# A change to a kernel

A Trainium2 kernel in raw Bass. Each change is traced through the code before it is run; then its result is given, and at the end why.

## The inputs

From the reference program:

~~~python
D_MODEL = 1024
BATCH = 1
SEQ = 512
DEPTH = 2
DEC_BATCH = 1
DEC_SEQ = 32
PAST_LEN = 1024
CHUNK = 64
N_EVEN = (DEPTH + 1) // 2
N_ODD = DEPTH // 2
D_A = D_MODEL // 2
D_B = D_MODEL // 2
CONV_A_WIDTH = 31
POOL_WINDOWS = (2, 4, 8, 16)
N_POOL_GROUPS = len(POOL_WINDOWS)
D_POOL_GROUP = D_B // N_POOL_GROUPS
POOL_BUF = max(POOL_WINDOWS) - 1
D_IN_EVEN = 2 * D_A + D_B
D_C = D_MODEL
CONV_C_WIDTH = 3
PEER_HEADS = 8
PEER_NKEYS = 128
PEER_EXPERTS = PEER_NKEYS * PEER_NKEYS
PEER_TOPK = 16
PEER_DQ = 256
PEER_DHALF = PEER_DQ // 2
PEER_BLOCK = 128
N_MOD = 6
EPS = 1e-6
kernel_name = 'hybrid_conv_pool_peer_stream_step'
~~~

The reference program's inputs, by name, type and shape:

~~~text
x_prompt: float32 [1, 512, 1024]
x_sample: float32 [1, 32, 1024]
state_conv_a: float32 [1, 1, 30, 512]
state_pool_b: float32 [1, 1, 15, 512]
state_conv_c: float32 [1, 1, 2, 1024]
c_prompt: float32 [1, 1024]
c_sample: float32 [1, 1024]
norm_mix_g: float32 [2, 1024]
norm_ffn_g: float32 [2, 1024]
w_ada: float32 [2, 1024, 6144]
b_ada: float32 [2, 6144]
w_in_even: float32 [1, 1024, 1536]
dw_a: float32 [1, 31, 512]
db_a: float32 [1, 512]
ln_a_g: float32 [1, 512]
ln_a_b: float32 [1, 512]
w_pool: float32 [1, 4, 128, 128]
pool_scale: float32 [1, 512]
w_out_even: float32 [1, 1024, 1024]
w_in_odd: float32 [1, 1024, 3072]
dw_c: float32 [1, 3, 1024]
w_out_odd: float32 [1, 1024, 1024]
peer_wq: float32 [2, 1024, 2048]
peer_k1: float32 [2, 8, 128, 128]
peer_k2: float32 [2, 8, 128, 128]
peer_u: float32 [2, 16384, 1024]
peer_v: float32 [2, 16384, 1024]
final_g: float32 [1024]
~~~

## The kernel

This version passes the check below. Parts that the changes do not touch are left out, as marked.

~~~python
from contextlib import ExitStack, contextmanager
import numpy as np
import concourse.bass as bass
from concourse import mybir
ALU = mybir.AluOpType
ACT = mybir.ActivationFunctionType
AX = mybir.AxisListType
F32 = mybir.dt.float32
F16 = mybir.dt.float16
U32 = mybir.dt.uint32
P = 128
D = 1024
KD = D // P
LAYERS = 2
NP_, NS_ = 512, 32
T = NP_ + NS_
# ... lines 17 to 19 left out
KA = DA // P
# ... lines 21 to 23 left out
HEADS, NKEYS, TOPK = 8, 128, 16
# ... lines 25 to 29 left out
PAIRS = 4
U_SCALE, W_SCALE = 32.0, 16.0
GROUPS = NKEYS // 4
BODIES = GROUPS // 2
AHEAD = GROUPS
SUB = 8
# ... lines 36 to 47 stand in the diff
EARLY = 4
FIRST_SLOTS = (0, 2, 1, 3)
# ... lines 50 to 57 left out
ODD_ORDER = (2, 3, 4, 5, 0, 1)
EA_PAD, EB_PAD, EC_PAD = WA - 1, PB, WC - 1
EA_W, EB_W, EC_W = T + 2 * EA_PAD, T + 2 * EB_PAD, T + 2 * EC_PAD
# ... lines 61 to 71 left out
    def at(self, ahead=0):
# ... lines 73 to 92 left out
class Walk:
# ... lines 94 to 97 left out
        (self.act if reader == "act" else self.dve).n += n
        return self.use.n - 1
# ... lines 100 to 111 stand in the diff
    for tile in ROUTE:
        for i in range(SPAN[tile]):
            for j in range(4):
                block[m, j] = n
# ... lines 116 to 133 left out
TURN_NO = {_t: ROUTE.index(_t) + 1 for _t in ROUTE}
# ... lines 135 to 147 left out
def place(u):
    return PAIR_OF[u]
# ... lines 150 to 166 left out
FIRST_USES = POOL_AT + KA + 1
def _schedule():
    use = act = 0
    pairs = [u % (PAIRS - 1) for u in range(FIRST_USES)]
# ... lines 171 to 197 left out
def build(nc, xT, vectors, state_a, state_b, state_c, w_pool, keys, whole_w, split_w, U, V,
          out_y, out_ap, out_as, out_bp, out_bs, out_cp, out_cs, gates_dram, act_dram, x_dram):
    with ExitStack() as ctx:
        def sb(name, shape, dt=F32):
            return ctx.enter_context(nc.sbuf_tensor(name, shape, dt))
        def sem(name):
            return ctx.enter_context(nc.semaphore(name))
        X = sb("X", [P, KD, T])
        H = sb("H", [P, KD, T])
        ACCF = sb("ACC", [P, KD * T])
        ACC = ACCF[:, :].rearrange("p (k t) -> p k t", k=KD)
# ... lines 209 to 214 left out
        ident = sb("ident", [P, P])
        iota = sb("iota", [P, TOPK])
        pairs = sb("pairs", [P, P, 2], F16)
        mod = sb("mod", [P, LAYERS, 6 * KD, 2])
        scale = sb("scale", [P, LAYERS, 2, KD, 2])
        stat = sb("stat", [P, 3, T])
# ... lines 221 to 227 stand in the diff
            v = arena[:, at:at + n]
            if dt is not F32:
                v = v.bitcast(dt)
            names = "abcd"[:len(shape)]
            if len(shape) > 1:
                sizes = {k: s for k, s in zip(names, shape)}
                v = v.rearrange(f"p ({' '.join(names)}) -> p {' '.join(names)}", **sizes)
            return v
# ... lines 236 to 244 left out
        EA = part(0, KA, EA_W)
        EB = part(2416, KA, EB_W)
        CONV = part(4712, KA, EB_W)
# ... lines 248 to 250 left out
        PT = part(12448, 2, KA, EB_W)
        ada_at = [part(7008, SLOT), part(12448, SLOT), ring[:, 1, :], ring[:, 3, :],
                  H[:, :, :].rearrange("p k t -> p (k t)")[:, 0:SLOT], ring[:, 1, :], ring[:, 0, :]]
        taps = [home[:, i * P:(i + 1) * P] for home, n in (
            (part(17040, 8 * P), 8), (early[:, 1464:1464 + 4 * P], 4), (part(11104, 2 * P), 2), (taps_home, 2)) for i in range(n)]
        BG = part(0, KD, T)
# ... lines 257 to 268 stand in the diff
        ZT = part(8704 + QBUF * T, 4, NKEYS)
        QS = part(8704 + QBUF * T + 4 * NKEYS, NQ, NS_)
        V16 = arena[:, 14848:15872].rearrange("p (t h j k) -> p t h j k", t=4, h=HEADS, j=2)
        V5 = part(15872, 2, 2, TOPK)
# ... lines 273 to 289 left out
        GG = small[:, 400:528].rearrange("p (h k) -> p h k", h=HEADS)
        P8 = small[:, 528:656].bitcast(U32).rearrange("p (h k) -> p h k", h=HEADS)
        KEYS = small[:, 656:912].rearrange("p (j n) -> p j n", j=2)
        stage = ACCF[:, 0:4096].rearrange("p (s g t e) -> p s g t e", s=2, g=BODIES, t=BATCH)
        HM = [a.bitcast(F16).rearrange("p (s k t) -> p s k t", s=2, k=KD) for a in (ACCF[:, :], part(8768, KD * T))]
        X16 = X[:, :, :].rearrange("p k t -> p (k t)").bitcast(F16).rearrange("p (k n) -> p k n", k=KD)
        def h16(k, h, s):
# ... lines 297 to 305 stand in the diff
        vec_in, x_in, state_in, pool_in, keys_in = (sem(x) for x in "vec_in x_in state_in pool_in keys_in".split())
        mm_done = sem("mm_done")
        act_read = sem("act_read")
        dve_read = sem("dve_read")
        consts_made, pads_made, c_in = sem("consts_made"), sem("pads_made"), sem("c_in")
        ada_in = [sem(f"ada_in{i}") for i in range(7)]
        early_high, early_split = sem("early_high"), sem("early_split")
        rows_done, rows_read, turn_done, turn_read = (sem(x) for x in "rows_done rows_read turn_done turn_read".split())
        pooled, z_made, z_high = sem("pooled"), sem("z_made"), sem("z_high")
        c_sigmoid, cact_ready, mod_ready = sem("c_sigmoid"), sem("cact_ready"), sem("mod_ready")
        sq_ready, std_ready, xn_ready, h_ready = (sem(x) for x in "sq_ready std_ready xn_ready h_ready".split())
        glu_ready, conv_ready, centered, ln_sig, z_ready = (
            sem(x) for x in "glu_ready conv_ready centered ln_sig z_ready".split())
        shifted, exped, gates_ready = sem("shifted"), sem("exped"), sem("gates_ready")
        hot_ready, keys_found = sem("hot_ready"), sem("keys_found")
        g_written = [sem(f"g_written{i}") for i in range(2)]
        raw_in = [sem(f"raw_in{i}") for i in range(2)]
        high_made = [sem(f"high_made{i}") for i in range(2)]
        split = [sem(f"split{i}") for i in range(2)]
        act_stored = [sem(f"act_stored{i}") for i in range(2)]
        act_in = [sem(f"act_in{i}") for i in range(2)]
        x_stored, x_back = sem("x_stored"), sem("x_back")
        hm_high, hm_split = sem("hm_high"), sem("hm_split")
        h_high, h_split, wf_ready, w_high = sem("h_high"), sem("h_split"), sem("wf_ready"), sem("w_high")
# ... lines 330 to 336 stand in the diff
        g_in, w_ready = sem("g_in"), sem("w_ready")
        dve_step, pool_step, y_ready, y_out, state_out = (sem(x) for x in "dve_step pool_step y_ready y_out state_out".split())
        SEG = ((0, NP_, 0), (NP_, T, 1))
        mod_at = {"sh1": 0, "sc1": 1, "g1": 2, "sh2": 3, "sc2": 4, "g2": 5}
        CONSTS = 5
        MID = NP_ // 2
        COLS = (slice(0, MID), slice(MID, T))
        HALF_SEG = (((0, MID, 0),), ((MID, NP_, 0), (NP_, T, 1)))
        PASSES = ((0, 0), (0, 1), (1, 0))
        def ps(u, n=T):
            return PS[:, place(u), 0:n]
        def ps_row(u):
            return PS[:, place(u), AT_PS:AT_PS + T]
# ... lines 350 to 356 stand in the diff
            def load_ada(s):
                i, before = ada_buffer(s)
                if before is not None:
                    sp.wait_ge(rows_done, before + 1)
                sp.dma_start(ada_at[i], whole_w[s]).then_inc(ada_in[i], 16)
            def load_raw(lane, src, n):
                if n is not None:
                    sp.wait_ge(split[lane], n)
                sp.dma_start(raw[lane], src).then_inc(raw_in[lane], 16)
            def group_of(source, l, group):
                return source[l, group] if isinstance(group, int) else \
                    source[l, bass.ds(group, 1)].rearrange("o p n -> (o p) n")
# ... lines 369 to 375 stand in the diff
                        if n == 2:
                            load_raw(0, split_w[0], None)
                        load_ada(s)
                    sp.wait_ge(rows_done, FIRST_SLOTS.index(1) + 1)
# ... lines 380 to 383 left out
                    sp.wait_ge(hm_split, KD)
                    load_ada(EARLY + 2)
                    sp.wait_ge(split[1], 1)
# ... lines 387 to 401 left out
                else:
                    for i in range(IN_SLOTS[1] + 4):
                        if i < IN_SLOTS[1]:
                            src = split_w[7 + ODD_ORDER[i]]
                        elif i < IN_SLOTS[1] + 2:
                            src = whole_w[2 * ADA_SLOTS + 2 + i - IN_SLOTS[1]]
                        else:
                            src = split_w[7 + i - 2]
                        load_raw(i % 2, src, BEFORE[0][i % 2] + GROUPS + i // 2)
                    q_slot = 7 + IN_SLOTS[1] + 2
                sp.dma_start(keyT[:, :, :], keys[l]).then_inc(keys_in, 16)
                for h in range(2):
                    sp.wait_ge(dve_read, RESIDUAL[l][h])
                    sp.dma_start(x_dram.rearrange("p (k t) -> p k t", k=KD)[:, :, COLS[h]], X[:, :, COLS[h]]).then_inc(x_stored, 16)
                for lane in range(2):
# ... lines 417 to 422 stand in the diff
                    load_raw(lane, ahead_of, BEFORE[l][lane] + m // 2 + 1)
                def store_act(m):
                    sp.wait_ge(act_read, U_ACT[l] + BLOCK_AT[m, 3] + 1)
                    sp.dma_start(act_dram[:, m, :], ahead[:, m % 2, :, :].rearrange("p j t -> p (j t)")).then_inc(
                        act_stored[m % 2], 16)
# ... lines 428 to 434 stand in the diff
                    for i in range(SPAN[tile]):
                        u_turn(m)
# ... lines 437 to 442 left out
                for m in range(GROUPS - 2, GROUPS):
                    u_turn(m)
                    if m == GROUPS - 2:
                        for s in range(2):
                            sp.wait_ge(g_written[s], 16 * (l + 1) * NBATCH // 2)
# ... lines 448 to 457 stand in the diff
                sp.wait_ge(mm_done, U_USE[l] + U_USES)
                sp.dma_start(X[:, :, :].rearrange("p k t -> p (k t)"), x_dram).then_inc(x_back, 16)
                def next_g(body):
# ... lines 461 to 479 stand in the diff
                v_turn(BODIES - 2)
            for h in range(2):
                for i in range(4):
                    sp.wait_ge(y_ready, KD * h + 2 * i + 2)
                    sp.dma_start(out_y[:, 2 * i:2 * i + 2, COLS[h]], H[:, 2 * i:2 * i + 2, COLS[h]]).then_inc(y_out, 16)
            sp.wait_ge(y_out, 16 * 8)
            sp.wait_ge(state_out, 16 * 6)
        @block.tensor
        def _(pe):
# ... lines 489 to 503 left out
            def project(u, i, h, ks, start, stop, ready=None):
                for k in ks:
                    if ready is not None:
                        ready(k)
                    for c in range(2):
                        at = k * 512 + (2 * i + c) % 4 * P
                        for n, (pw, ph) in enumerate(PASSES):
                            mm = pe.matmul(ps_pair(u, h)[:, c, :], parts[i // 2][:, pw, at:at + P], Z16[:, ph, k, COLS[h]],
# ... lines 512 to 602 left out
            def queries(l):
# ... lines 604 to 607 left out
                for c in range(4, NQ):
# ... lines 609 to 612 left out
                    for k in range(KD):
                        for n, (pw, ph) in enumerate(PASSES):
                            for half in range(2):
                                mm = pe.matmul(ps_row(u)[:, COLS[half]], parts[lane][:, pw, k * 512 + c % 4 * P:k * 512 + (c % 4 + 1) * P],
# ... lines 617 to 622 left out
            def scores(l, c):
                u = begin("act")
                pe.wait_ge(act_read, Q_ACT[l] + QUERY_AT[c] + 1)
                for t in range(4):
                    mm = pe.matmul(PS[:, place(u), t * P:(t + 1) * P], QT[:, c % QBUF, t * P:(t + 1) * P], keyT[:, c, :],
                                   start=True, stop=True)
                mm.then_inc(mm_done, 1)
            def sample_scores(l):
                u = begin("act")
                pe.wait_ge(act_read, Q_ACT[l] + QUERY_AT[NQ - 1] + 1)
                for x in range(4):
                    for g in range(4):
                        c, at = 4 * g + x, g * NS_
# ... lines 636 to 647 stand in the diff
                for k in range(KD):
                    for n, (pu, ph) in enumerate(PASSES):
                        for half in range(2):
# ... lines 651 to 663 stand in the diff
                    b, e = 4 * half + i // 2, i % 2
                    for n in range(2):
                        mm = pe.matmul(ps(u, 1024)[:, i * P:(i + 1) * P], E2[:, buf, b, :, e], G1[:, buf, n, b, :, e],
                                       start=(n == 0), stop=(n == 1))
                mm.then_inc(mm_done, 1)
            def expert_chunk(lane, grp, c, halves, first=False, last=False):
                i = c // 2
                for j in range(4):
                    if c == 0 and 0 in halves:
                        pe.wait_ge(w_ready, wts.at(j + 1))
# ... lines 674 to 680 stand in the diff
            def v_group(lane, first=False):
                pe.wait_ge(split[lane], lanes[lane].at(1))
                for c in range(KD):
                    mm = expert_chunk(lane, lane, c, range(2), first)
                mm.then_inc(v_done, 1)
                wts.n += 4
                lanes[lane].n += 1
            def last_v_group(l):
                split_ready(1)
                def pair(i, h):
                    u = w.take("dve")
                    for c in range(2):
                        mm = expert_chunk(1, 1, 2 * i + c, (h,), last=True)
                    mm.then_inc(mm_done, 1)
                    last[place(u)] = ("dve", w.dve.at())
                for i in range(4):
# ... lines 697 to 703 stand in the diff
                    half_sums(2 * l + 1, 1, begin("dve"))
                wts.n += 4
            for l in range(LAYERS):
                if l == 0:
# ... lines 708 to 712 left out
                    column_sums(begin("dve"), H, range(KD), KD, sq_ready, 1).then_inc(mm_done, 1)
# ... lines 714 to 759 left out
                    for n, k in enumerate((0, 1, 3, 2)):
# ... lines 761 to 764 left out
                        for a, b, s in SEG:
                            mm = pe.matmul(ps(u_sum)[:, a:b], ones[:, :], CONV[:, k, a + s * EA_PAD:b + s * EA_PAD],
# ... lines 767 to 781 left out
                else:
# ... lines 783 to 788 left out
                    for i in range(4):
                        if i % 2 == 0:
                            split_ready(i // 2)
                        project(begin("dve"), i, 0, range(KD), True, True,
                                lambda k: pe.wait_ge(z_ready, KA + k + 1)).then_inc(mm_done, 1)
# ... lines 794 to 796 left out
                for tile in ROUTE:
                    for i in range(SPAN[tile]):
                        lane = m % 2
                        pe.wait_ge(split[lane], lanes[lane].at(1))
# ... lines 801 to 807 stand in the diff
                                gate_step((FIRST_BATCH[tile] + s // 2) % 2, s % 2)
                        lanes[lane].n += 1
                        m += 1
                for m in range(GROUPS - 2, GROUPS):
                    lane = m % 2
                    pe.wait_ge(split[lane], lanes[lane].at(1))
# ... lines 814 to 823 left out
        def _(act):
            w, lanes, cast = Walk(), (Count(), Count()), Count()
            def next_use():
                act.wait_ge(mm_done, w.use.at(1))
                return w.take("act")
# ... lines 829 to 899 left out
            for l in range(LAYERS):
# ... lines 901 to 1052 left out
                act.copy(S5, PS[:, place(u), 0:512].rearrange("p (x n) -> p x n", x=4)).then_inc(act_read, 1)
                def gelu(dst):
                    u = next_use()
                    act.activation(dst, ps_row(u), ACT.Gelu_apprx_tanh,
                                   scale=1.0 / U_SCALE).then_inc(act_read, 1)
                def room(m):
# ... lines 1059 to 1065 stand in the diff
                    act.activation(GT, ps(u)[:, 2 * P:3 * P], ACT.Copy, scale=W_SCALE).then_inc(act_read, 1)
                def take_gates(n, half):
# ... lines 1068 to 1071 left out
                    act.copy(stage[:, n % 2, :, SUB * half:SUB * (half + 1), :],
                             ps(u, 1024).rearrange("p (t g e) -> p g t e", t=SUB, e=8)).then_inc(act_read, 1)
                m = 0
                for tile in ROUTE:
                    for i in range(SPAN[tile]):
                        room(m)
# ... lines 1078 to 1084 stand in the diff
                            for s in gate_steps(tile, i, j):
                                take_gates(FIRST_BATCH[tile] + s // 2, s % 2)
# ... lines 1087 to 1129 left out
        def _(pool):
            steps = 0
            def link(ins):
                nonlocal steps
                steps += 1
                ins.then_inc(pool_step, 1)
                pool.wait_ge(pool_step, steps)
# ... lines 1137 to 1151 left out
            for l in range(LAYERS):
                if l:
                    pool.wait_ge(w_ready, NKEYS + 2)
                    pool.memset(EC[:, :, 0:EC_PAD], 0.0).then_inc(pads_made, 1)
                    pool.dma_start(EC[:, :, EC_PAD + NP_:2 * EC_PAD + NP_], state_c).then_inc(c_in, 16)
# ... lines 1157 to 1176 stand in the diff
            carried = [0]
            def next_use():
                dve.wait_ge(mm_done, w.use.at(1))
                return w.take("dve")
            def link(ins):
                ins.then_inc(dve_step, 1)
                step.n += 1
                settle(dve_step, step.at())
# ... lines 1185 to 1196 left out
            def half_inverse_root(norm, h, meanwhile=None):
                t, u = COLS[h], next_use()
                dve.tensor_scalar(stat[:, 0, t], ps_pair(u, h)[:, 0, :], 1.0 / D, EPS, ALU.mult, ALU.add).then_inc(dve_read, 1)
                if meanwhile is not None:
                    meanwhile()
                dve.wait_ge(half_root, 2 * norm + h + 1)
                link(dve.tensor_tensor(stat[:, 1, t], stat[:, 0, t], stat[:, 2, t], ALU.mult))
                link(dve.tensor_tensor(stat[:, 1, t], stat[:, 1, t], stat[:, 2, t], ALU.mult))
                link(dve.tensor_scalar(stat[:, 1, t], stat[:, 1, t], -0.5, 1.5, ALU.mult, ALU.add))
                link(dve.tensor_tensor(stat[:, 2, t], stat[:, 1, t], stat[:, 2, t], ALU.mult))
            def half_norm(norm, h, dst, meanwhile=None):
                half_inverse_root(norm, h, meanwhile)
                t, made = COLS[h], (2 * norm + h) * KD
                for k in range(KD):
                    dve.tensor_tensor(H[:, k, t], X[:, k, t], stat[:, 2, t], ALU.mult).then_inc(half_xn, 1)
                if norm % 2 == 0:
                    dve.wait_ge(x_stored, 16 * (norm + h + 1))
                for k in range(KD):
                    dve.wait_ge(half_mod, made + k + 1)
                    dve.tensor_copy(dst(0, k), H[:, k, t]).then_inc(h_high, 1)
                    dve.wait_ge(h_high, made + k + 1)
                    dve.tensor_tensor(dst(1, k), H[:, k, t], dst(0, k), ALU.subtract).then_inc(h_split, 1)
# ... lines 1219 to 1263 left out
            for l in range(LAYERS):
# ... lines 1265 to 1501 left out
                    if c % 4 == 3:
                        low(c // 4 % 2, U_SCALE)
# ... lines 1504 to 1512 stand in the diff
                def candidates(best, n):
                    link(dve.tensor_tensor(CAND[:, 0:n, :].rearrange("p h (a b) -> p h a b", a=TOPK),
                                           best[:, :, 0, :].unsqueeze(3).to_broadcast(shape(n)),
                                           best[:, :, 1, :].unsqueeze(2).to_broadcast(shape(n)), ALU.add))
# ... lines 1517 to 1544 left out
                def normalize(tile, n):
                    dve.wait_ge(exped, l * len(ROUTE) + TURN_NO[tile])
                    link(dve.tensor_reduce(ZS[:, 0:n], GG[:, 0:n, :], AX.X, ALU.add))
                    link(dve.reciprocal(RZ[:, 0:n], ZS[:, 0:n]))
# ... lines 1549 to 1557 stand in the diff
                    link(dve.tensor_copy(ROW_I, by_1))
                    link(dve.tensor_scalar(ROW_I, ROW_I, 2, None, ALU.logical_shift_right))
                    link(dve.tensor_copy(PART_A, ROW_I))
                    link(dve.scalar_tensor_tensor(out=PART_A, in0=PART_A, scalar=508.0, in1=by_1, op0=ALU.mult, op1=ALU.add))
                    link(dve.scalar_tensor_tensor(out=PART_A, in0=by_2, scalar=4.0, in1=PART_A, op0=ALU.mult, op1=ALU.add))
# ... lines 1563 to 1584 stand in the diff
                    one.then_inc(dve_step, 1)
                    step.n += 1
# ... lines 1587 to 1591 left out
                for tile in ROUTE:
# ... lines 1593 to 1595 left out
                    for i in range(SPAN[tile]):
# ... lines 1597 to 1600 left out
                            link(pick(0, n))
                        if i == (0 if tile == SAMPLE else 2):
# ... lines 1603 to 1623 stand in the diff
                        m += 1
# ... lines 1625 to 1631 stand in the diff
                def weights_low(group):
                    grp = group % 2
                    for j in range(4):
                        wf.n += 1
                        dve.wait_ge(w_high, wf.at())
                        dve.tensor_tensor(WT[:, grp, 1, j, :], AB[:, grp, j, :], WT[:, grp, 0, j, :], ALU.subtract).then_inc(
                            w_ready, 1)
                def final(ks, h):
                    for k in ks:
                        dve.scalar_tensor_tensor(out=H[:, k, COLS[h]], in0=X[:, k, COLS[h]], scalar=vecs("final_g")[:, k:k + 1],
# ... lines 1642 to 1682 stand in the diff
                    expert_pair(i, 0)
                if not last:
                    low(0, U_SCALE)
                for i in range(2, 4):
                    expert_pair(i, 0)
# ... lines 1688 to 1696 stand in the diff
                    final(range(2), 0)
                expert_pair(3, 1)
                if last:
                    final(range(2, KD), 0)
                dve.wait_ge(dve_read, w.dve.at())
            half_inverse_root(3, 1)
            final(range(KD), 1)
def kernel(**inputs):
# ... lines 1705 to 1731 left out
    split = [slots(w) for w in (x["w_in_even"][0], x["peer_wq"][0], x["w_in_odd"][0], x["peer_wq"][1])]
# ... lines 1733 to 1762 left out
~~~

## The check

Each version is built for the chip and then run in the instruction-level simulator with its race detector on. The run must end, and the outputs must be finite and agree with the reference within bounds. A version can fail by a data race, a semaphore race, a deadlock, NaN or inf, wrong values, a read of memory that it has not written, or a refusal by the build. The simulator fills memory that was never written with NaN and refuses most reads of bytes that still belong to an earlier tile.

## Change 1, to the kernel above

~~~diff
--- before.py
+++ after.py
@@ -36,12 +36,17 @@
 BATCH = 2 * SUB
 QBUF = 4
 SAMPLE = 4
-ROUTE = (SAMPLE, 0, 1, 2, 3)
-SPAN = {SAMPLE: 2, 0: 7, 1: 7, 2: 7, 3: 7}
-PICKS = NS_ * HEADS * TOPK // P
-V_HOMES = 4
-SUMS_FROM, SUMS_BY = 8, 2
-TILE_BATCHES = {t: 0 if t == SAMPLE else P // BATCH for t in ROUTE}
+OWN_TILE = 3
+ROUTE = (SAMPLE, OWN_TILE, 0, 1, 2)
+SPAN = {SAMPLE: 4, OWN_TILE: 5, 0: 7, 1: 7, 2: 7}
+OWN = 128
+OWN_AT = OWN_TILE * P
+OWN_SEG = slice(OWN_AT, OWN_AT + OWN)
+DENSE = T - OWN
+PICKS = HEADS * TOPK
+BLOCK = 4
+V_HOMES = 8
+TILE_BATCHES = {t: (NS_ if t == SAMPLE else P - OWN if t == OWN_TILE else P) // BATCH for t in ROUTE}
 NBATCH = sum(TILE_BATCHES.values())
 ADA_SLOTS, IN_SLOTS, OUT_SLOTS, Q_SLOTS = 12, (3, 6), 2, 4
 BEFORE = ((5, 4), (5 + GROUPS + 6, 4 + GROUPS + 6))
@@ -100,12 +105,18 @@
     def steps(self, act=0, dve=0):
         return (self.use, act + dve), (self.act, act), (self.dve, dve)
 def turn_group(tile):
-    return None if tile == SAMPLE else SPAN[tile] - 3
+    if TILE_BATCHES[tile] == 0:
+        return None
+    return SPAN[tile] - (3 if TILE_BATCHES[tile] == P // BATCH else 2)
 def gate_steps(tile, i, j):
-    if tile == SAMPLE:
-        return range(0)
+    if TILE_BATCHES[tile] < P // BATCH:
+        return range(j, j + 1) if TILE_BATCHES[tile] and i == SPAN[tile] - 1 else range(0)
     first = i - (SPAN[tile] - 2)
     return range(8 * first + 2 * j, 8 * first + 2 * j + 2) if first >= 0 else range(0)
+def dense_at(tile, b):
+    if tile == SAMPLE:
+        return NP_ - OWN + b * BATCH
+    return tile * P + b * BATCH
 def _u_phase():
     n = m = 0
     block, gate, turned = {}, {}, {}
@@ -221,7 +232,7 @@
         carrier = sb("carrier", [P, 4])
         arena = sb("arena", [P, 18176])
         taps_home = sb("taps", [P, 2 * P])
-        spare_home = sb("fold", [P, NS_])
+        spare_home = sb("which", [P, 1])
         def part(at, *shape, dt=F32):
             n = int(np.prod(shape))
             assert at + n <= 18176, at + n
@@ -257,12 +268,11 @@
         EC = part(4352, KD, EC_W)
         YO = part(13120, KD, EC_W)
         YS = early[:, 0:D]
-        v_home = [ACCF[:, i * D:(i + 1) * D] for i in range(V_HOMES)]
-        own = taps_home[:, :].rearrange("p (a n) -> p a n", a=8)
-        OWN_ACT, OWN_GATE, OWN_W, PART_A, PART_B = (own[:, i, :] for i in range(5))
-        ACT_I, ROW_I = own[:, 5, :].bitcast(U32), own[:, 6, :].bitcast(U32)
-        WHICH = own[:, 7, 0:1]
-        FOLD = spare_home[:, :]
+        v_home = [home[:, i * D:(i + 1) * D] for home in (ACCF, H[:, :, :].rearrange("p k t -> p (k t)"))
+                  for i in range(V_HOMES // 2)]
+        OWN_GATE, OWN_ACT, OWN_W = part(17408, PICKS), part(17536, PICKS), part(17664, PICKS)
+        ACT_I, ROW_I = part(17792, PICKS, dt=U32), part(17920, PICKS, dt=U32)
+        WHICH = spare_home[:, 0:1]
         S = part(0, 4, NQ, NKEYS)
         S5 = part(8192, 4, NKEYS)
         QT = part(8704, QBUF, T)
@@ -297,9 +307,10 @@
             at = NP_ * h + WIDTHS[h] * s
             return X16[:, k, at:at + WIDTHS[h]]
         ahead = H[:, :, :].rearrange("p (a j) t -> p a j t", a=2)
-        AB = part(0, 2, 4, NP_)
-        GB = arena[:, 4096:4096 + 2 * NP_ * 8]
-        WT = part(12288, 2 * 4 * NP_).bitcast(F16).rearrange("p (g s j t) -> p g s j t", g=2, s=2, j=4)
+        AB = part(0, 2, 4, DENSE)
+        GB = arena[:, 4096:4096 + 2 * DENSE * 8]
+        WT = part(12288, 2 * 4 * DENSE).bitcast(F16).rearrange("p (g s j t) -> p g s j t", g=2, s=2, j=4)
+        PART_A = part(6656, PICKS)
         raw = [ring[:, i, :] for i in range(2)]
         parts = [ring[:, 2 + i, :].bitcast(F16).rearrange("p (s n) -> p s n", s=2) for i in range(2)]
         PS = ctx.enter_context(nc.psum_tensor("PS", [P, PAIRS, 1024], F32))
@@ -330,7 +341,7 @@
         half_sq, half_root, half_xn, half_mod = (sem(x) for x in "half_sq half_root half_xn half_mod".split())
         squares_added = sem("squares_added")
         v_done = sem("v_done")
-        rows_found, own_in, sums_done, fold_made = (sem(x) for x in "rows_found own_in sums_done fold_made".split())
+        rows_found, own_in, sums_done = (sem(x) for x in "rows_found own_in sums_done".split())
         v_in = [sem(f"v_in{i}") for i in range(V_HOMES)]
         spare = sb("spare", [P, 1])
         taps_made = sem("taps_made")
@@ -350,7 +361,8 @@
         def ps_pair(u, h):
             return PS[:, place(u), :].rearrange("p (b c) -> p b c", b=2)[:, :, 0:WIDTHS[h]]
         def ps_expert(i, h):
-            return PS[:, 2 * h + i // 2, 512 * (i % 2):512 * (i % 2) + 512].rearrange("p (b c) -> p b c", b=2)
+            n = (MID, DENSE - MID)[h]
+            return PS[:, 2 * h + i // 2, 512 * (i % 2):512 * (i % 2) + 2 * n].rearrange("p (b c) -> p b c", b=2)
         block = ctx.enter_context(nc.Block())
         @block.sync
         def _(sp):
@@ -369,7 +381,7 @@
             sp.dma_start(vec[:, :], vectors).then_inc(vec_in, 16)
             sp.dma_start(X[:, :, :], xT).then_inc(x_in, 16)
             view = gates_dram.rearrange("p g t e -> g p (t e)")
-            of_prompt = act_dram.rearrange("p m (j t) -> p m j t", j=4)
+            of_token = act_dram.rearrange("p m (j t) -> p m j t", j=4)
             for l in range(LAYERS):
                 if l == 0:
                     for n, s in enumerate(FIRST_SLOTS):
@@ -417,6 +429,11 @@
                     load_raw(lane, split_w[q_slot + lane], BEFORE[l][lane] - 1)
                 for lane in range(2):
                     load_raw(lane, U[l, lane], BEFORE[l][lane])
+                def load_act(lane, src):
+                    for at, to in ((0, OWN_AT), (OWN_SEG.stop, T)):
+                        n = to - at
+                        dst = 0 if at == 0 else OWN_AT
+                        sp.dma_start(AB[:, lane, :, dst:dst + n], src[:, :, at:to]).then_inc(act_in[lane], 16)
                 def u_turn(m):
                     lane = m % 2
                     ahead_of = U[l, m + 2] if m + 2 < GROUPS else V[l, m + 2 - GROUPS]
@@ -428,7 +445,7 @@
                 def spill(tile, b):
                     n = FIRST_BATCH[tile] + b
                     sp.wait_ge(act_read, U_ACT[l] + GATE_AT[tile, 2 * b + 1] + 1)
-                    sp.dma_start(gates_dram[:, :, tile * P + b * BATCH:tile * P + (b + 1) * BATCH, :],
+                    sp.dma_start(gates_dram[:, :, dense_at(tile, b):dense_at(tile, b) + BATCH, :],
                                  stage[:, n % 2, :, :, :]).then_inc(g_written[n % 2], 16)
                 m = 0
                 for tile in ROUTE:
@@ -448,10 +465,10 @@
                         for k in range(2):
                             if k:
                                 sp.wait_ge(g_in, 16 * (l * BODIES + k))
-                            sp.dma_start(GB[:, k * NP_ * 8:(k + 1) * NP_ * 8], view[k][:, 0:NP_ * 8]).then_inc(g_in, 16)
+                            sp.dma_start(GB[:, k * DENSE * 8:(k + 1) * DENSE * 8], view[k][:, 0:DENSE * 8]).then_inc(g_in, 16)
                         for k in range(2):
                             sp.wait_ge(act_stored[k], 16 * (l * BODIES + 1))
-                            sp.dma_start(AB[:, k, :, :], of_prompt[:, k, :, 0:NP_]).then_inc(act_in[k], 16)
+                            load_act(k, of_token[:, k, :, :])
                     store_act(m)
                 for lane in range(2):
                     sp.wait_ge(act_stored[lane], 16 * (l + 1) * BODIES)
@@ -461,19 +478,18 @@
                     sp.wait_ge(w_ready, body * 8 + (l * NKEYS + 10))
                     sp.wait_ge(g_in, body * 16 + 16 * (l * BODIES + 2))
                     if isinstance(body, int):
-                        dst, src = GB[:, (body % 2) * NP_ * 8:(body % 2 + 1) * NP_ * 8], view[body + 2][:, 0:NP_ * 8]
+                        dst, src = GB[:, (body % 2) * DENSE * 8:(body % 2 + 1) * DENSE * 8], view[body + 2][:, 0:DENSE * 8]
                     else:
-                        dst = GB[:, bass.ds((body % 2) * (NP_ * 8), NP_ * 8)]
-                        src = view[bass.ds(body + 2, 1)].rearrange("o p n -> (o p) n")[:, 0:NP_ * 8]
+                        dst = GB[:, bass.ds((body % 2) * (DENSE * 8), DENSE * 8)]
+                        src = view[bass.ds(body + 2, 1)].rearrange("o p n -> (o p) n")[:, 0:DENSE * 8]
                     sp.dma_start(dst, src).then_inc(g_in, 16)
                 def v_turn(body):
                     for lane in range(2):
                         group = body * 2 + (2 + lane)
                         load_raw(lane, group_of(V, l, group), body + (BEFORE[l][lane] + BODIES + 1))
                         sp.wait_ge(w_ready, body * 8 + (l * NKEYS + 4 * lane + 4 + 2))
-                        src = of_prompt[:, group, :, 0:NP_] if isinstance(group, int) else \
-                            of_prompt[:, bass.ds(group, 1), :, :].rearrange("p o j t -> p (o j) t")[:, :, 0:NP_]
-                        sp.dma_start(AB[:, lane, :, :], src).then_inc(act_in[lane], 16)
+                        load_act(lane, of_token[:, group, :, :] if isinstance(group, int) else
+                                 of_token[:, bass.ds(group, 1), :, :].rearrange("p o j t -> p (o j) t"))
                 with sp.Fori(0, BODIES - 2) as body:
                     v_turn(body)
                     next_g(body)
@@ -636,12 +652,12 @@
                         mm = pe.matmul(PS[at:at + NS_, place(u), x * NKEYS:(x + 1) * NKEYS], QS[:, c, :], keyT[:, c, :],
                                        start=True, stop=True)
                 mm.then_inc(mm_done, 1)
-            def fold_samples(l):
+            def own_to_columns(l):
                 u = begin("dve")
-                pe.wait_ge(fold_made, 1)
                 pe.wait_ge(sums_done, PICKS * (l + 1))
                 for k in range(KD):
-                    mm = pe.matmul(ps(u)[:, k * NS_:(k + 1) * NS_], YS[:, k * P:(k + 1) * P], FOLD, start=True, stop=True)
+                    mm = pe.matmul(ps(u, D)[:, k * P:k * P + OWN], YS[0:OWN, k * P:(k + 1) * P], ident[0:OWN, 0:OWN],
+                                   start=True, stop=True)
                 mm.then_inc(mm_done, 1)
             def u_block(lane, j):
                 u = begin("act")
@@ -651,13 +667,23 @@
                             mm = pe.matmul(ps_row(u)[:, COLS[half]], parts[lane][:, pu, k * 512 + j * P:k * 512 + (j + 1) * P],
                                            h16(k, half, ph), start=(k == n == 0), stop=(k == KD - 1 and n == 2))
                 mm.then_inc(mm_done, 1)
-            def turn_picks(n):
+            def turn_picks(n, sample):
                 u = begin("act")
                 pe.wait_ge(keys_found, n)
                 pe.wait_ge(gates_ready, n)
-                for j in range(2):
-                    pe.transpose(ps(u)[:, j * P:(j + 1) * P], KEYS[:, j, :], ident[:, :])
-                pe.transpose(ps(u)[:, 2 * P:3 * P], GG.rearrange("p h k -> p (h k)"), ident[:, :]).then_inc(mm_done, 1)
+                if sample:
+                    for g in range(4):
+                        at = g * NS_
+                        for j in range(2):
+                            pe.matmul(PS[at:at + NS_, place(u), j * P:j * P + NS_], KEYS[:, j, 0:NS_], ident[:, at:at + NS_],
+                                      start=True, stop=True)
+                        mm = pe.matmul(PS[at:at + NS_, place(u), 2 * P:2 * P + NS_], GG[:, 0:2, :].rearrange("p h k -> p (h k)"),
+                                       ident[:, at:at + NS_], start=True, stop=True)
+                else:
+                    for j in range(2):
+                        pe.transpose(ps(u)[:, j * P:(j + 1) * P], KEYS[:, j, :], ident[:, :])
+                    mm = pe.transpose(ps(u)[:, 2 * P:3 * P], GG.rearrange("p h k -> p (h k)"), ident[:, :])
+                mm.then_inc(mm_done, 1)
             def gate_step(buf, half):
                 u = begin("act")
                 for i in range(SUB):
@@ -674,7 +700,7 @@
                     for n, (pv, pw) in enumerate(PASSES):
                         for h in halves:
                             mm = pe.matmul(ps_expert(i, h)[:, c % 2, :], parts[lane][:, pv, j * D + c * P:j * D + (c + 1) * P],
-                                           WT[:, grp, pw, j, h * MID:(h + 1) * MID],
+                                           WT[:, grp, pw, j, (0, MID)[h]:(MID, DENSE)[h]],
                                            start=(first and c % 2 == 0 and j == n == 0), stop=(last and j == 3 and n == 2),
                                            skip_group_check=True)
                 return mm
@@ -697,7 +723,7 @@
                     pair(i, 0)
                 pair(0, 1)
                 half_sums(2 * l + 1, 0, begin("dve"))
-                fold_samples(l)
+                own_to_columns(l)
                 for i in range(1, 4):
                     pair(i, 1)
                 if l + 1 == LAYERS:
@@ -801,7 +827,7 @@
                         for j in range(4):
                             u_block(lane, j)
                             if j == 0 and i == turn_group(tile):
-                                turn_picks(l * len(ROUTE) + TURN_NO[tile])
+                                turn_picks(l * len(ROUTE) + TURN_NO[tile], tile == SAMPLE)
                             for s in gate_steps(tile, i, j):
                                 if s % 2 == 0:
                                     pe.wait_ge(hot_ready, l * NBATCH + FIRST_BATCH[tile] + s // 2 + 1)
@@ -1059,7 +1085,7 @@
                     stored = l * BODIES + m // 2
                     if stored:
                         act.wait_ge(act_stored[m % 2], 16 * stored)
-                def take_picks(n):
+                def take_picks():
                     u = next_use()
                     act.copy(IT, ps(u, 2 * P).rearrange("p (j t) -> p j t", j=2))
                     act.activation(GS[:, 0, :], ps(u)[:, 2 * P:3 * P], ACT.Copy, scale=W_SCALE)
@@ -1078,7 +1104,7 @@
                         for j in range(4):
                             gelu(ahead[:, m % 2, j, :])
                             if j == 0 and i == turn_group(tile):
-                                take_picks(tile)
+                                take_picks()
                             if (i, j) == ((1, 0) if tile == SAMPLE else (2, 1)):
                                 act.wait_ge(shifted, l * len(ROUTE) + TURN_NO[tile])
                                 act.activation(GG, GG, ACT.Exp).then_inc(exped, 1)
@@ -1157,20 +1183,28 @@
                 pool.wait_ge(rows_found, l + 1)
                 for s in range(2):
                     pool.wait_ge(g_written[s], 16 * (l + 1) * NBATCH // 2)
-                def gather_rows(i):
+                def gather_row(i):
+                    home = i % V_HOMES
                     if i >= V_HOMES:
                         pool.wait_ge(sums_done, PICKS * l + i - V_HOMES + 1)
-                    pool.indirect_dma_start(v_home[i % V_HOMES], None, V.rearrange("l g p (j n) -> (l g p j) n", j=4),
-                                            bass.IndirectOffsetOnAxis(ap=ROW_I[:, i:i + 1], axis=0)).then_inc(v_in[i % V_HOMES], 16)
-                for i in range(V_HOMES):
-                    gather_rows(i)
+                    pool.indirect_dma_start(v_home[home][0:OWN, :], None, V.rearrange("l g p (j n) -> (l g p j) n", j=4),
+                                            bass.IndirectOffsetOnAxis(ap=ROW_I[0:OWN, i:i + 1], axis=0)).then_inc(v_in[home], 16)
+                def gather_act(i):
+                    pool.indirect_dma_start(OWN_ACT[0:OWN, i:i + 1], None, act_dram.rearrange("p m (n o) -> (p m n) o", o=1),
+                                            bass.IndirectOffsetOnAxis(ap=ACT_I[0:OWN, i:i + 1], axis=0)).then_inc(own_in, 16)
+                for i in range(V_HOMES // 2):
+                    gather_row(i)
                 for lane in range(2):
                     pool.wait_ge(act_stored[lane], 16 * (l + 1) * BODIES)
-                for i in range(PICKS):
-                    pool.indirect_dma_start(OWN_ACT[:, i:i + 1], None, act_dram.rearrange("p m (n o) -> (p m n) o", o=1),
-                                            bass.IndirectOffsetOnAxis(ap=ACT_I[:, i:i + 1], axis=0)).then_inc(own_in, 16)
-                for i in range(V_HOMES, PICKS):
-                    gather_rows(i)
+                for i in range(2 * BLOCK):
+                    gather_act(i)
+                for i in range(V_HOMES // 2, V_HOMES):
+                    gather_row(i)
+                for n in range(2, PICKS // BLOCK):
+                    for i in range(BLOCK * n, BLOCK * (n + 1)):
+                        gather_act(i)
+                    for i in range(BLOCK * n, BLOCK * (n + 1)):
+                        gather_row(i)
         @block.vector
         def _(dve):
             w, step, lanes, wf = Walk(), Count(), (Count(), Count()), Count()
@@ -1504,9 +1538,9 @@
                 dve.wait_ge(act_read, q_done + 2 * NQ + 1)
                 link(find(lambda x: V5[:, x // 2, x % 2, :], lambda x: I5[:, x // 2, x % 2, :], lambda x: S5[:, x, :], 4))
                 if l == 0:
-                    link(dve.tensor_reduce(FOLD, ident[:, :].rearrange("p (g t) -> p t g", g=4), AX.X, ALU.add))
-                    link(dve.tensor_tensor(PART_A, FOLD, pairs[:, 0:NS_, 0], ALU.mult))
-                    dve.tensor_reduce(WHICH, PART_A, AX.X, ALU.add).then_inc(fold_made, 1)
+                    link(dve.tensor_tensor(taps_home[:, 0:P], ident[:, :], pairs[:, :, 0], ALU.mult))
+                    link(dve.tensor_reduce(WHICH, taps_home[:, 0:P], AX.X, ALU.add))
+                    link(dve.tensor_scalar(WHICH, WHICH, float(OWN_AT), None, ALU.add))
                 u_base = w.use.n
                 def shape(n):
                     return [P, n, TOPK, TOPK]
@@ -1549,9 +1583,8 @@
                     dve.tensor_tensor(GG[:, 0:n, :], GG[:, 0:n, :], RZ[:, 0:n].unsqueeze(2).to_broadcast([P, n, TOPK]),
                                       ALU.mult).then_inc(gates_ready, 1)
                 def rows_of_picks():
-                    by_1, by_2 = KEYS[:, 0, 0:PICKS], KEYS[:, 1, 0:PICKS]
+                    by_1, by_2 = KEYS[:, 0, :], KEYS[:, 1, :]
                     link(dve.tensor_scalar(PART_A, by_1, float(T), WHICH, ALU.mult, ALU.add))
-                    link(dve.tensor_scalar(PART_A, PART_A, float(NP_), None, ALU.add))
                     link(dve.scalar_tensor_tensor(out=PART_A, in0=by_2, scalar=float(AHEAD * 4 * T), in1=PART_A,
                                                   op0=ALU.mult, op1=ALU.add))
                     link(dve.tensor_copy(ACT_I, PART_A))
@@ -1563,22 +1596,31 @@
                     link(dve.tensor_scalar(PART_A, PART_A, float(l * NKEYS * NKEYS), None, ALU.add))
                     dve.tensor_copy(ROW_I, PART_A).then_inc(rows_found, 1)
                 def own_sum(i):
-                    home, by = v_home[i % V_HOMES], OWN_W[:, i:i + 1]
-                    dve.wait_ge(v_in[i % V_HOMES], 16 * (l * (PICKS // V_HOMES) + i // V_HOMES + 1))
+                    home = i % V_HOMES
+                    rows, by = v_home[home][0:OWN, :], OWN_W[0:OWN, i:i + 1]
+                    dve.wait_ge(v_in[home], 16 * (l * (PICKS // V_HOMES) + i // V_HOMES + 1))
                     if i:
                         dve.wait_ge(sums_done, PICKS * l + i)
-                        ins = dve.scalar_tensor_tensor(out=YS, in0=home, scalar=by, in1=YS, op0=ALU.mult, op1=ALU.add)
+                        ins = dve.scalar_tensor_tensor(out=YS[0:OWN, :], in0=rows, scalar=by, in1=YS[0:OWN, :],
+                                                       op0=ALU.mult, op1=ALU.add)
                     else:
-                        ins = dve.tensor_scalar(YS, home, by, None, ALU.mult)
+                        ins = dve.tensor_scalar(YS[0:OWN, :], rows, by, None, ALU.mult)
                     ins.then_inc(sums_done, 1)
+                def own_block(n):
+                    at = slice(BLOCK * n, BLOCK * (n + 1))
+                    dve.wait_ge(own_in, 16 * (PICKS * l + BLOCK * (n + 1)))
+                    link(dve.tensor_tensor(OWN_W[0:OWN, at], OWN_ACT[0:OWN, at], OWN_GATE[0:OWN, at], ALU.mult))
+                    for i in range(BLOCK * n, BLOCK * (n + 1)):
+                        own_sum(i)
                 def hot(tile, b):
                     n = FIRST_BATCH[tile] + b
                     if n >= 2:
                         before = [(t, n - 2 - FIRST_BATCH[t]) for t in ROUTE if 0 <= n - 2 - FIRST_BATCH[t] < TILE_BATCHES[t]][0]
                         dve.wait_ge(mm_done, u_base + GATE_AT[before[0], 2 * before[1] + 1] + 1)
                     buf = n % 2
+                    at = b * BATCH + (OWN if tile == OWN_TILE else 0)
                     def of(values):
-                        return values[:, b * BATCH:(b + 1) * BATCH].rearrange("p (b e) -> p b e", e=2).unsqueeze(2).to_broadcast(
+                        return values[:, at:at + BATCH].rearrange("p (b e) -> p b e", e=2).unsqueeze(2).to_broadcast(
                             [P, SUB, P, 2])
                     row = pairs[:, :, :].unsqueeze(1).to_broadcast([P, SUB, P, 2])
                     one = dve.tensor_tensor(G1[:, buf, 1, :, :, :], row, of(IT[:, 0, :]), ALU.is_equal)
@@ -1603,21 +1645,20 @@
                             pick(1, n).then_inc(keys_found, 1)
                         if i == (1 if tile == SAMPLE else 2):
                             normalize(tile, n)
-                        if tile == SAMPLE and i == 0:
-                            dve.wait_ge(keys_found, l * len(ROUTE) + 1)
+                        if tile == OWN_TILE and i == 2:
+                            dve.wait_ge(keys_found, l * len(ROUTE) + TURN_NO[tile])
                             rows_of_picks()
-                        if tile == SAMPLE and i == 1:
-                            dve.wait_ge(gates_ready, l * len(ROUTE) + 1)
-                            link(dve.tensor_scalar(OWN_GATE, GG[:, 0:2, :].rearrange("p h k -> p (h k)"), W_SCALE, None, ALU.mult))
+                            dve.wait_ge(gates_ready, l * len(ROUTE) + TURN_NO[tile])
+                            link(dve.tensor_scalar(OWN_GATE, GG[:, :, :].rearrange("p h k -> p (h k)"), W_SCALE, None, ALU.mult))
                         if i == turn_group(tile):
                             dve.wait_ge(act_read, q_done + 2 * NQ + 1 + TURN_AT[tile] + 1)
                             link(dve.tensor_tensor(GS[:, 1, :], GT, GS[:, 0, :], ALU.subtract))
                             hot(tile, 0)
                             hot(tile, 1)
-                        if tile != SAMPLE and i == turn_group(tile) + 1:
+                        if TILE_BATCHES[tile] == 8 and i == turn_group(tile) + 1:
                             for b in range(2, 6):
                                 hot(tile, b)
-                        if tile != SAMPLE and i == turn_group(tile) + 2:
+                        if TILE_BATCHES[tile] == 8 and i == turn_group(tile) + 2:
                             for b in range(6, 8):
                                 hot(tile, b)
                         low(m % 2, U_SCALE)
@@ -1625,7 +1666,7 @@
                 w.take("act", U_USES)
                 def weigh(group):
                     grp = group % 2
-                    gates = GB[:, (group // 2 % 2) * NP_ * 8:(group // 2 % 2 + 1) * NP_ * 8].rearrange("p (t e) -> p t e", e=8)
+                    gates = GB[:, (group // 2 % 2) * DENSE * 8:(group // 2 % 2 + 1) * DENSE * 8].rearrange("p (t e) -> p t e", e=8)
                     for j in range(4):
                         a = AB[:, grp, j, :]
                         dve.tensor_tensor(a, a, gates[:, :, 4 * grp + j], ALU.mult).then_inc(wf_ready, 1)
@@ -1642,41 +1683,44 @@
                                                  in1=stat[:, 2, COLS[h]], op0=ALU.mult, op1=ALU.mult).then_inc(y_ready, 1)
                 def expert_pair(i, h):
                     next_use()
+                    pieces = ((0, MID, 0),) if h == 0 else ((MID, OWN_AT, 0),) + (
+                        ((OWN_SEG.stop, NP_, 0),) if OWN_SEG.stop < NP_ else ()) + ((NP_, T, 1),)
                     for c in range(2):
-                        k, t = 2 * i + c, slice(h * MID, (h + 1) * MID)
-                        ins = dve.scalar_tensor_tensor(out=X[:, k, t], in0=ps_expert(i, h)[:, c, :],
+                        k = 2 * i + c
+                        for a, b, s in pieces:
+                            at = a - h * MID - (OWN if a >= OWN_SEG.stop else 0)
+                            ins = dve.scalar_tensor_tensor(out=X[:, k, a:b], in0=ps_expert(i, h)[:, c, at:at + b - a],
+                                                           scalar=mod[:, l, mod_at["g2"] * KD + k, s:s + 1],
+                                                           in1=X[:, k, a:b], op0=ALU.mult, op1=ALU.add)
+                    ins.then_inc(dve_read, 1)
+                def own_back():
+                    v = ps(next_use(), D).rearrange("p (k t) -> p k t", k=KD)
+                    for k in range(KD):
+                        ins = dve.scalar_tensor_tensor(out=X[:, k, OWN_SEG], in0=v[:, k, 0:OWN],
                                                        scalar=mod[:, l, mod_at["g2"] * KD + k, 0:1],
-                                                       in1=X[:, k, t], op0=ALU.mult, op1=ALU.add)
+                                                       in1=X[:, k, OWN_SEG], op0=ALU.mult, op1=ALU.add)
                     ins.then_inc(dve_read, 1)
-                def samples_back():
-                    v = ps(next_use(), KD * NS_).rearrange("p (k t) -> p k t", k=KD)
-                    at = mod_at["g2"] * KD
-                    own_y = YS[:, 0:KD * NS_].rearrange("p (k t) -> p k t", k=KD)
-                    link(dve.tensor_tensor(own_y, v, mod[:, l, at:at + KD, 1:2].to_broadcast([P, KD, NS_]), ALU.mult))
-                    dve.tensor_tensor(X[:, :, NP_:T], X[:, :, NP_:T], own_y, ALU.add).then_inc(dve_read, 1)
                 def final(ks, h):
                     for k in ks:
                         dve.scalar_tensor_tensor(out=H[:, k, COLS[h]], in0=X[:, k, COLS[h]], scalar=vecs("final_g")[:, k:k + 1],
                                                  in1=stat[:, 2, COLS[h]], op0=ALU.mult, op1=ALU.mult).then_inc(y_ready, 1)
-                dve.wait_ge(act_in[0], 16 * (l * BODIES + 1))
+                dve.wait_ge(act_in[0], 32 * (l * BODIES + 1))
                 dve.wait_ge(g_in, 16 * (l * BODIES + 1))
                 weigh(0)
                 low(0, 1.0)
                 weights_low(0)
+                block = 0
                 for g in range(1, GROUPS):
-                    dve.wait_ge(act_in[g % 2], 16 * (l * BODIES + g // 2 + 1))
+                    dve.wait_ge(act_in[g % 2], 32 * (l * BODIES + g // 2 + 1))
                     dve.wait_ge(g_in, 16 * (l * BODIES + g // 2 + 1))
                     if g > 1:
                         dve.wait_ge(v_done, (GROUPS - 1) * l + g - 1)
                     weigh(g)
                     low(g % 2, 1.0)
                     weights_low(g)
-                    if g == SUMS_FROM:
-                        dve.wait_ge(own_in, 16 * PICKS * (l + 1))
-                        link(dve.tensor_tensor(OWN_W, OWN_ACT, OWN_GATE, ALU.mult))
-                    if SUMS_FROM <= g < SUMS_FROM + PICKS // SUMS_BY:
-                        for d in range(SUMS_BY):
-                            own_sum(SUMS_BY * (g - SUMS_FROM) + d)
+                    while block < (g - 1) * PICKS // (BLOCK * (GROUPS - 2)):
+                        own_block(block)
+                        block += 1
                 last = l + 1 == LAYERS
                 dve.wait_ge(x_back, 16 * (l + 1))
                 for i in range(2):
@@ -1688,9 +1732,9 @@
                 expert_pair(0, 1)
                 dve.wait_ge(dve_read, w.dve.at() - 1)
                 if last:
-                    half_inverse_root(3, 0, samples_back)
+                    half_inverse_root(3, 0, own_back)
                 else:
-                    half_norm(1, 0, lambda s, k: HM[1][:, s, k, COLS[0]], samples_back)
+                    half_norm(1, 0, lambda s, k: HM[1][:, s, k, COLS[0]], own_back)
                 for i in range(1, 3):
                     expert_pair(i, 1)
                 if last:
~~~

### Trace

1. Hunks in order.
- Constants: OWN_TILE=3, ROUTE (4,3,0,1,2), SPAN 4,5,7,7,7, OWN=128, DENSE=416, PICKS=128, BLOCK=4, V_HOMES=8, and batches per tile.
- turn_group, gate_steps and dense_at: sample tile takes the gate path, own tile does not.
- spare_home shrinks to [P,1]. v_home spans ACCF and H. OWN_* move to arena 17408..18048.
- AB, GB and WT are sized by DENSE. PART_A sits at arena 6656.
- fold_made is removed. ps_expert is narrowed for h=1.
- SP: load_act (two DMAs on act_in), spill offsets, GB lengths.
- PE: own_to_columns, turn_picks with a sample form, WT column slices. ACT: take_picks loses its argument.
- Pool: row and activation gathers are interleaved, on v_in and own_in.
- DVE: WHICH, rows_of_picks, own_sum, own_block, hot, expert_pair, own_back, act_in waits of 32.

2. Group count. 4+5+7+7+7 = 30 = GROUPS-2, so the two trailing groups stay. Batches: sample 32/16=2, own 0, the others 8 each, so NBATCH=26. Each parity gets 13 spills per layer, and `16 * (l + 1) * NBATCH // 2` = 208(l+1) = 16*13(l+1). The count agrees.

3. Gate steps. Sample: turn_group 4-2=2, hot(0) and hot(1) at i=2, gate steps 0..3 at i=3. Full tiles: turn at 4, then steps 0..7 at i=5 and 8..15 at i=6. Own tile: turn_group is None and no step is issued. The spill loop is partly left out; nothing can be said of it.

4. DRAM columns. dense_at puts tiles 0..2 at 0..383 and samples at 384+16b, up to 415. The read takes DENSE*8 values, so it covers exactly what was written. load_act copies tokens 0..383 to AB 0..383 and 512..543 to AB 384..415: the same order.

5. act_in. Each load adds 16 twice. DVE waits `32 * (l * BODIES + g // 2 + 1)`, the full sum of both DMAs. Can the next load's increments help to meet it? The next load waits for w_ready from the group that DVE weighed after this wait, so no third DMA is in flight. Closed.

6. Arena. AB is 0..3328, GB 4096..10752, WT 12288..15616, each inside its former range. PART_A 6656..6784 lies in S (tile 3) and in GB. It is used only in rows_of_picks, in the U phase; GB is loaded at m=GROUPS-2, after later DVE, PE and ACT work. The top-16 values sit in V16, outside S, though the line that finishes finding is left out. Besides the printed `taps` (17040..18064) and `YO`, what else may occupy 17408..18048 could stand in lines left out too.

7. Homes. Homes 0..3 overlay stage; Pool waits g_written in full before writing them. Homes 4..7 overlay `ahead`; `gather_row` for 4..7 follows `pool.wait_ge(act_stored[lane], 16 * (l + 1) * BODIES)`, the full total of stores. Reuse at i>=8 waits sums_done for i-8. Each home has its own v_in, and only one gather per home is in flight: wait values are 16*(16l + i//8 + 1), and 128/8=16. Closed.

8. Sample turn. For g, `lhsT=KEYS[:, j, 0:32]` and `ident[:, at:at+32]` give out[m,n]=KEYS[at+n,j,m] on partitions at..at+31: legal column tiles, all with start=True and no accumulation. ACT then reads all 128 columns; columns 32.. are stale data of earlier uses, but hot uses only columns 0..31 there. A never-written column would need a pair whose first 256 columns were unused before; the schedule lines are left out.

9. Index arithmetic. WHICH = p+384. ACT_I = key1*544 + WHICH + key2*32*4*544, at most about 8.9 million, below 2^24, so fp32 is exact. KEYS is read after keys_found reaches l*5+2 and before the next tile's picks, on the same engine. Good.

10. Return of own tokens. own_to_columns writes eight 128-column blocks, four per bank, [channel, token]. own_back adds to X columns 384..511 with g2 column 0. expert_pair h=1 touches 256..383 from PSUM 0..127 and 512..543 from 128..159. Disjoint and complete. Whether place(u) now holds two free banks rests on left-out schedule lines.

11. own_in. Pool: `for i in range(2 * BLOCK): gather_act(i)` issues eight indirect DMAs, each `.then_inc(own_in, 16)`, with no wait between them. DVE own_block(0): `dve.wait_ge(own_in, 16 * (PICKS * l + BLOCK * (n + 1)))` = 64 at l=0, then reads OWN_ACT columns 0..3. Do the 64 increments have to come from gathers 0..3? The DMA page of the Trainium skill says that each of the 16 engines posts its own +1 as it finishes, and that with two DMAs in flight on one semaphore an intermediate threshold can pass before the earlier DMA has landed. Gathers 4..7 can supply up to 64 increments themselves, so the wait can be met with gather 0 unfinished.

12. Does some other wait repair it? own_sum(0) waits v_in[0] only after OWN_W is formed, and v_in counts row gathers, not activations. Being on one Pool queue gives no completion order by the same page. The removed code waited `16 * PICKS * (l + 1)`, the whole total, which no subset could meet; that wait goes away.

13. Middle trip. Block 10 waits 16*44=704. Acts 44..47 are issued after row 43, which waits sums_done for 36 sums, so blocks up to 8 are done but block 10's wait is not passed. Its threshold too can be met by block 11's increments. Last trip: block 31 waits 2048, the full layer total, and is sound. Elsewhere the code keeps partial waits apart: `if k: sp.wait_ge(g_in, ...)` before the second GB load, and next_g waits g_in before issuing.

14. Deadlock. Row 8 waits sum 0; own_block(0) needs acts 0..3 and row 0, both issued before it. Block n needs acts and rows 4n..4n+3, which wait on sums up to 4n-4 at most, so they precede. DVE's `block < (g - 1) * 128 // 120` reaches 32 at g=31. No cycle.

15. Weighing. Counts, shapes and buffers close where printed. The fault met first is own_in: up to eight or more gathers in flight share one semaphore and DVE waits for intermediate totals. It is present on every schedule as a wait that different increments can meet, in layer 0 at own_block(0). The stale OWN_ACT read is its consequence. A detector that takes one Pool queue as ordered would leave a pass possible. The forecast is a semaphore race.

Verdict before the run: it fails with a semaphore race (chance of passing: 27 in 100).

### Result

The version failed with a semaphore race.

~~~text
SemaphoreRace: DVE (I-27151) waits for semaphore $171 own_in >= 64, which can be met by Pool (I-23772) (incremented it to 16), Pool (I-23775) (incremented it to 32), Pool (I-23778) (incremented it to 48), Pool (I-23781) (incremented it to 64) and also by Pool (I-23808) (incremented it to 144), Pool (I-23811) (incremented it to 160), Pool (I-23814) (incremented it to 176), Pool (I-23817) (incremented it to 192): on hardware the wait may pass after either.
~~~

## Trying a fix

Step 11 found it: `own_in >= 64` is `own_block(0)`; 16 to 64 are gathers 0..3, and the message's rivals, 144 to 192, are gathers 8..11. Every partial threshold needs its block's own increments, so blocks rotate over four semaphores, keeping the interleaving of gathers and sums.

~~~diff
--- before.py
+++ after.py
@@ -342,5 +342,6 @@
         squares_added = sem("squares_added")
         v_done = sem("v_done")
-        rows_found, own_in, sums_done = (sem(x) for x in "rows_found own_in sums_done".split())
+        rows_found, sums_done = (sem(x) for x in "rows_found sums_done".split())
+        own_in = [sem(f"own_in{i}") for i in range(4)]
         v_in = [sem(f"v_in{i}") for i in range(V_HOMES)]
         spare = sb("spare", [P, 1])
@@ -1192,5 +1193,6 @@
                 def gather_act(i):
                     pool.indirect_dma_start(OWN_ACT[0:OWN, i:i + 1], None, act_dram.rearrange("p m (n o) -> (p m n) o", o=1),
-                                            bass.IndirectOffsetOnAxis(ap=ACT_I[0:OWN, i:i + 1], axis=0)).then_inc(own_in, 16)
+                                            bass.IndirectOffsetOnAxis(ap=ACT_I[0:OWN, i:i + 1], axis=0)).then_inc(
+                                                own_in[i // BLOCK % len(own_in)], 16)
                 for i in range(V_HOMES // 2):
                     gather_row(i)
@@ -1609,5 +1611,6 @@
                 def own_block(n):
                     at = slice(BLOCK * n, BLOCK * (n + 1))
-                    dve.wait_ge(own_in, 16 * (PICKS * l + BLOCK * (n + 1)))
+                    lane_blocks = PICKS // BLOCK // len(own_in)
+                    dve.wait_ge(own_in[n % len(own_in)], 16 * BLOCK * (l * lane_blocks + n // len(own_in) + 1))
                     link(dve.tensor_tensor(OWN_W[0:OWN, at], OWN_ACT[0:OWN, at], OWN_GATE[0:OWN, at], ALU.mult))
                     for i in range(BLOCK * n, BLOCK * (n + 1)):
~~~

Gathers of block m follow row 4m-1, which waits for 4(m-2) sums, so the wait of block m-4 has already passed. Each semaphore serves eight blocks a layer, and `rows_found` separates the layers. Every wait then needs all four gathers. Three more semaphores are a small risk. A larger one is a hidden fault in left-out lines: the PSUM pair of `own_to_columns`, stale sample columns, or what else may occupy arena 17408 to 18048. Chance of passing: 77 in 100.

The patched version passed the check.

The pass confirms that in the simulator each block's wait now counts only that block's four gathers and earlier ones already awaited; the patched version was not run on a chip. The patch cures the fault and gives up neither overlap nor any part of the change. It spends four semaphores where the row waits would allow three. Four divides the 32 blocks evenly. `v_in` already has one semaphore per home.

## Why change 1 failed

The DMA page of the Trainium skill decides it: each engine posts its own +1, so with two DMAs in flight on one semaphore an intermediate count does not say whose data has landed. A chip could be harmed too (not run), because DVE could multiply unlanded `OWN_ACT` columns. Before the change, `16 * PICKS * (l + 1)` was the whole total, which no subset of the gathers could meet.

The trace in hindsight. Steps 11 and 12 decided it and hold: eight gathers issued unwaited against a wait of 64, with the total wait removed. Step 8 is short in one count: `take_picks` also reads `ps(u)[:, 2 * P:3 * P]`, so the columns that must have been written before are the first 384 of the pair, not the first 256. Step 13's numbers recount: row 43 waits for 36 sums, nine blocks; block 10 waits 704; block 31 waits 2048. The example pair of step 11, gathers 4..7, is not the one reported, though the same page rule covers it. The failing result settles the doubt in step 15 that a detector might take one Pool queue as ordered. The patched version leaves the other lines as they are, so its pass closes for the simulator the doubts that rested on left-out lines: spill loop (3), arena neighbours (6), stale columns (8), free banks (10).

To carry over. When a wait for the full total of many DMAs is split into per-block waits, check that each later block's DMA on the same semaphore is issued only after the earlier block's wait has passed, or after the issuer has itself waited until the DMAs which that wait counts are complete; queue order does not help. Count how many blocks the issuer can have outstanding before a back-pressure wait holds it, and use at least that many semaphores in rotation.
